# A change to a kernel

A Trainium2 kernel in Tile. Each change is traced through the code before it is run; then its result is given, and at the end why.

## The inputs

From the reference program:

~~~python
D_MODEL = 1024
BATCH = 1
SEQ = 256
DEPTH = 2
N_MIXERS = 2
BLOCK_Q = 128
DA_HEADS = 8
DA_HEAD_DIM = 64
SB_HEADS = 16
SB_HEAD_DIM = 64
REL_BUCKETS = 32
REL_MAX_DIST = 128
MOE_GROUPS = 4
MOE_EXPERTS_PER_GROUP = 8
MOE_TOP_K = 2
MOE_HIDDEN = 512
N_EXPERTS = MOE_GROUPS * MOE_EXPERTS_PER_GROUP
DEEPNORM_ALPHA = (2 * DEPTH) ** 0.25
DEEPNORM_BETA = (8 * DEPTH) ** -0.25
LN_EPS = 1e-5
RMS_EPS = 1e-6
NEG_INF = -1e30
N_DA_LAYERS = (DEPTH + 1) // 2
N_SB_LAYERS = DEPTH // 2
kernel_name = "hybrid_diffattn_stickbreak_hmoe_deepnorm"
~~~

The reference program's inputs, by name, type and shape:

~~~text
x: float32 [1, 256, 1024]
rel_table: float32 [32, 8]
da_wq: float32 [1, 1024, 1024]
da_wk: float32 [1, 1024, 1024]
da_wv: float32 [1, 1024, 1024]
da_wo: float32 [1, 1024, 1024]
da_lq1: float32 [1, 64]
da_lk1: float32 [1, 64]
da_lq2: float32 [1, 64]
da_lk2: float32 [1, 64]
da_subln_g: float32 [1, 128]
sb_wq: float32 [1, 1024, 1024]
sb_wk: float32 [1, 1024, 1024]
sb_wv: float32 [1, 1024, 1024]
sb_wo: float32 [1, 1024, 1024]
ln_mix_g: float32 [2, 1024]
ln_mix_b: float32 [2, 1024]
ln_ffn_g: float32 [2, 1024]
ln_ffn_b: float32 [2, 1024]
moe_w_group: float32 [2, 1024, 4]
moe_b_group: float32 [2, 4]
moe_w_expert: float32 [2, 1024, 32]
moe_b_expert: float32 [2, 32]
moe_w1: float32 [2, 32, 1024, 512]
moe_w3: float32 [2, 32, 1024, 512]
moe_w2: float32 [2, 32, 512, 1024]
~~~

## The kernel

This version passes the check below.

~~~python
import math
from contextlib import ExitStack
import concourse.bass as bass
import concourse.tile as tile
from concourse import mybir
from concourse._compat import with_exitstack
F32 = mybir.dt.float32
F32R = mybir.dt.float32r
BF = mybir.dt.bfloat16
I32 = mybir.dt.int32
AF = mybir.ActivationFunctionType
OP = mybir.AluOpType
AX = mybir.AxisListType
ET = mybir.EngineType
P = 128
D = 1024
S = 256
NT = S // P
KC = D // P
DEPTH = 2
N_EXP = 32
N_GRP = 4
EPG = 8
HID = 512
BUCKETS = 32
MAX_DIST = 128
ALPHA = (2 * DEPTH) ** 0.25
LAM_INIT = 0.8 - 0.6 * math.exp(0.0)
NEG = -1e30
CAP = 64
GRP = 256 // CAP
VEC = 384
RING = 12
@with_exitstack
def trunk(ctx: ExitStack, tc: tile.TileContext, a, out, dbg=None):
    nc = tc.nc
    ctx.enter_context(tc.manual_schedule())
    cp = ctx.enter_context(tc.tile_pool(name="cp", bufs=1))
    pS = ctx.enter_context(tc.tile_pool(name="pS", bufs=2, space=bass.MemoryType.PSUM))
    pA = ctx.enter_context(tc.tile_pool(name="pA", bufs=2, space=bass.MemoryType.PSUM))
    pY = ctx.enter_context(tc.tile_pool(name="pY", bufs=2, space=bass.MemoryType.PSUM))
    dr = ctx.enter_context(tc.tile_pool(name="dr", bufs=1, space=bass.MemoryType.DRAM))
    rg = ctx.enter_context(tc.tile_pool(name="rg", bufs=RING))
    def bankS():
        return pS.tile([P, 2, 512], F32, name="bS")
    def bankA():
        return pA.tile([P, 512], F32, name="bA")
    def bankY():
        return pY.tile([P, 512], F32, name="bY")
    stream = []
    def add_cols(w, h, i):
        v = w.rearrange("(k p) n -> p k n", p=P)
        stream.append((v[:, 4 * i:4 * i + 4, h * 512:(h + 1) * 512], 4, 512))
    for layer in range(DEPTH):
        pre = "da" if layer == 0 else "sb"
        for nm, h in (("_wq", 0), ("_wk", 0), ("_wq", 1), ("_wk", 1), ("_wv", 0), ("_wv", 1)):
            for i in range(2):
                add_cols(a[pre + nm][0], h, i)
        for i in range(2):
            for h in range(2):
                add_cols(a[pre + "_wo"][0], h, i)
        for e in range(N_EXP):
            v1 = a["moe_w1"][layer, e].rearrange("(k p) n -> p k n", p=P)
            v3 = a["moe_w3"][layer, e].rearrange("(k p) n -> p k n", p=P)
            v2 = a["moe_w2"][layer, e].rearrange("(c p) n -> p c n", p=P)
            for i in range(2):
                stream.append((v1[:, 4 * i:4 * i + 4], 4, 512))
                stream.append((v3[:, 4 * i:4 * i + 4], 4, 512))
            for i in range(2):
                stream.append((v2[:, 2 * i:2 * i + 2], 2, 1024))
    ring = {}
    state = {"issued": 0, "used": 0}
    def issue():
        n = state["issued"]
        if n == len(stream):
            return
        src, g, w = stream[n]
        t = rg.tile([P, 2048], F32, name="w").rearrange("p (g w) -> p g w", g=g)
        nc.sync.dma_start(t, src)
        ring[n] = t
        state["issued"] = n + 1
    def take(n):
        n0 = state["used"]
        state["used"] = n0 + n
        return [ring.pop(n0 + i) for i in range(n)]
    def refill(n):
        for _ in range(n):
            issue()
    tab = cp.tile([BUCKETS, 8], F32, name="tab")
    nc.sync.dma_start(tab, a["rel_table"])
    oneh0 = ctx.enter_context(tc.tile_pool(name="oneh", bufs=1))
    oneh = oneh0.tile([BUCKETS, VEC], F32, name="oneh")
    nc.sync.dma_start(oneh, a["c_bucket"])
    x = cp.tile([P, NT, D], F32, name="x")
    xv = a["x"][0].rearrange("(t p) d -> p t d", p=P)
    for t in range(NT):
        nc.sync.dma_start(x[:, t, :], xv[:, t, :])
    refill(4)
    jp = cp.tile([P, P], F32, name="jp")
    nc.gpsimd.iota(jp, pattern=[[1, P]], base=0, channel_multiplier=-1, allow_small_or_imprecise_dtypes=True)
    ident = cp.tile([P, P], F32, name="ident")
    nc.vector.tensor_scalar(ident, jp, 0.0, None, op0=OP.is_equal)
    identb = cp.tile([P, P], BF, name="identb")
    nc.vector.tensor_scalar(identb, jp, 0.0, None, op0=OP.is_equal)
    upb = cp.tile([P, P], BF, name="upb")
    nc.vector.tensor_scalar(upb, jp, 0.0, None, op0=OP.is_gt)
    oneb = cp.tile([P, P], BF, name="oneb")
    nc.vector.memset(oneb, 1.0)
    negu = cp.tile([P, P], F32, name="negu")
    nc.vector.tensor_scalar(negu, jp, 0.0, -1.0, op0=OP.is_le, op1=OP.mult)
    negone = cp.tile([P, P], F32, name="negone")
    nc.vector.memset(negone, -1.0)
    maskb = cp.tile([P, P], BF, name="maskb")
    nc.vector.tensor_scalar(maskb, jp, 0.0, NEG, op0=OP.is_le, op1=OP.mult)
    scaled = cp.tile([P, P], F32, name="scaled")
    nc.vector.tensor_scalar(scaled, ident, ALPHA, None, op0=OP.mult)
    io = cp.tile([P, 256], F32, name="io")
    nc.gpsimd.iota(io, pattern=[[1, 256]], base=1, channel_multiplier=0, allow_small_or_imprecise_dtypes=True)
    wt8 = cp.tile([P, 8], F32, name="wt8")
    nc.gpsimd.iota(wt8, pattern=[[-1, 8]], base=8, channel_multiplier=0, allow_small_or_imprecise_dtypes=True)
    flip = cp.tile([P, P], F32, name="flip")
    nc.gpsimd.iota(flip, pattern=[[1, P]], base=-(P - 1), channel_multiplier=1, allow_small_or_imprecise_dtypes=True)
    nc.vector.tensor_scalar(flip, flip, 0.0, None, op0=OP.is_equal)
    mhalf = cp.tile([P, 16], F32, name="mhalf")
    nc.vector.memset(mhalf, -0.5)
    wr = cp.tile([P, KC, 36], F32, name="wr")
    rb = cp.tile([P, 36], F32, name="rb")
    def row(ap, n):
        return bass.AP(tensor=ap.tensor, offset=ap.offset, ap=[[0, P], [1, n]])
    def load_layer(layer):
        nc.sync.dma_start(wr[:, :, 0:4], a["moe_w_group"][layer].rearrange("(k p) n -> p k n", p=P))
        nc.sync.dma_start(wr[:, :, 4:36], a["moe_w_expert"][layer].rearrange("(k p) n -> p k n", p=P))
        nc.sync.dma_start(rb[:, 0:4], row(a["moe_b_group"][layer], 4))
        nc.sync.dma_start(rb[:, 4:36], row(a["moe_b_expert"][layer], 32))
    def ln_stats(st, t, h, src):
        nc.vector.bn_stats(st[t][:, h, :], src)
    def ln_tiles():
        return [sm.tile([P, 2, 6], F32, name=f"st{t}") for t in range(NT)]
    def ln_scale(st, t):
        mv = sm.tile([P, 2], F32, name="mv")
        rs = sm.tile([P, 1], F32, name="rs")
        nc.vector.bn_aggr(mv, st[t])
        nc.vector.tensor_scalar(rs, mv[:, 1:2], 1e-5, None, op0=OP.add)
        nc.gpsimd.tensor_tensor(rs, rs, mhalf[:, 0:1], op=OP.pow)
        return mv, rs
    def ln_apply(t, src, mv, rs, gt):
        for h in range(2):
            c = slice(h * 512, (h + 1) * 512)
            nc.vector.scalar_tensor_tensor(x[:, t, c], src[h], mv[:, 0:1], gt[0][:, c], op0=OP.subtract, op1=OP.mult)
        z = x[:, t, :]
        nc.vector.scalar_tensor_tensor(z, z, rs, gt[1], op0=OP.mult, op1=OP.add)
    def halves(t):
        return [x[:, t, 0:512], x[:, t, 512:D]]
    sm = ctx.enter_context(tc.tile_pool(name="sm", bufs=2))
    def transpose_x(put):
        for t in range(NT):
            for k in range(0, KC, 4):
                ps = bankA()
                for kk in range(4):
                    nc.tensor.transpose(ps[:, kk * P:(kk + 1) * P], x[:, t, (k + kk) * P:(k + kk + 1) * P], ident)
                put(t, k, ps.rearrange("p (k n) -> p k n", k=4))
    def attention(layer, ph):
        def split(dh, dl, src, pool=False):
            (nc.vector.tensor_copy if pool else nc.scalar.copy)(dh, src)
            (nc.gpsimd if pool else nc.vector).tensor_tensor(dl, src, dh.bitcast(F32), op=OP.subtract)
        xh = ph.tile([P, KC, S], F32R, name="xh")
        xl = ph.tile([P, KC, S], F32R, name="xl")
        nc.scalar.preload_act_table_set("natural_log_exp_and_others")
        transpose_x(lambda t, k, ps: split(xh[:, k:k + 4, t * P:(t + 1) * P], xl[:, k:k + 4, t * P:(t + 1) * P], ps))
        oh, ol = {}, {}
        hold = {}
        def put_o(c, ps, scale=None):
            i = c // 4
            if c % 4 == 0:
                oh[i] = ph.tile([P, 4, S], F32R, name=("oh", "xh")[i])
                ol[i] = ph.tile([P, 4, S], F32R, name=("ol", "xl")[i])
            dh, dl = oh[i][:, c % 4, :], ol[i][:, c % 4, :]
            if scale is None:
                split(dh, dl, ps)
            else:
                nc.scalar.activation(dh, ps, AF.Copy, scale=scale)
                nc.vector.scalar_tensor_tensor(dl, ps, scale, dh.bitcast(F32), op0=OP.mult, op1=OP.subtract)
        npiece = [0]
        def piece():
            n = npiece[0]
            if n == 32:
                return None
            npiece[0] = n + 1
            if n % 2 == 0:
                hold["w"], = take(1)
            j = n % 2
            src = hold["w"][:, 2 * j:2 * j + 2, :]
            wh = ph.tile([P, 2, 512], F32R, name="wh", bufs=3)
            wl = ph.tile([P, 2, 512], F32R, name="wl", bufs=3)
            split(wh, wl, src, pool=n % 2 == 1)
            if j:
                refill(1)
            return wh, wl
        def proj_T(ps, k0, wh, wl):
            for cb in range(4):
                o = ps[cb // 2][:, (cb % 2) * 256:(cb % 2) * 256 + 256]
                cs = slice(cb * P, (cb + 1) * P)
                for kk in range(2):
                    k = k0 + kk
                    nc.tensor.matmul(o, wh[:, kk, cs], xh[:, k, :], start=k == 0 and cb % 2 == 0, stop=False,
                                     skip_group_check=True)
                    nc.tensor.matmul(o, wh[:, kk, cs], xl[:, k, :], start=False, stop=False, skip_group_check=True)
                    nc.tensor.matmul(o, wl[:, kk, cs], xh[:, k, :], start=False, stop=k == KC - 1,
                                     skip_group_check=True)
        def proj_N(ps, sh, sl, k0, c0, wh, wl):
            for t in range(NT):
                ts = slice(t * P, (t + 1) * P)
                for kk in range(2):
                    k = k0 + kk
                    c = c0 + kk
                    nc.tensor.matmul(ps[t], sh[:, c, ts], wh[:, kk, :], start=k == 0, stop=False)
                    nc.tensor.matmul(ps[t], sh[:, c, ts], wl[:, kk, :], start=False, stop=False)
                    nc.tensor.matmul(ps[t], sl[:, c, ts], wh[:, kk, :], start=False, stop=k == KC - 1)
        run = (diff_heads if layer == 0 else stick_heads)(ph, put_o)
        side = run.plan
        ahead = [piece(), piece()]
        acc = {}
        for u in range(32):
            ahead.append(piece())
            cur = ahead.pop(0)
            if u < 24:
                kind, q = divmod(u, 4)
                if q == 0:
                    ps = [bankA(), bankA()]
                if kind < 4:
                    proj_T(ps, 2 * q, *cur)
                else:
                    proj_N(ps, xh, xl, 2 * q, 2 * q, *cur)
                if q == 3:
                    if kind < 4:
                        d = ph.tile([P, 4, S], F32, name="qk"[kind % 2] + "T", bufs=2 - kind % 2)
                        for b in range(2):
                            sv = ps[b].rearrange("p (k n) -> p k n", k=2)
                            if kind % 2 == 0:
                                nc.scalar.mul(d[:, 2 * b:2 * b + 2, :], sv, 0.125)
                            else:
                                nc.vector.tensor_copy(d[:, 2 * b:2 * b + 2, :], sv)
                        (run.q, run.k)[kind % 2].append(d)
                    else:
                        v = ph.tile([P, NT, 512], F32, name="v")
                        nc.vector.tensor_copy(v[:, 0, :], ps[0])
                        nc.scalar.copy(v[:, 1, :], ps[1])
                        run.v.append(v)
            else:
                i, r = divmod(u - 24, 4)
                h, q = divmod(r, 2)
                if i == 0 and q == 0:
                    if h == 0:
                        acc[h] = [bankA(), bankA()]
                    else:
                        b2 = bankS()
                        acc[h] = [b2[:, 0], b2[:, 1]]
                proj_N(acc[h], oh[i], ol[i], 4 * i + 2 * q, 2 * q, *cur)
            if u == 24:
                gt = []
                for nm in ("ln_mix_g", "ln_mix_b"):
                    g = ph.tile([P, D], F32, name="qT", bufs=2)
                    nc.scalar.dma_start(g, row(a[nm][layer], D))
                    gt.append(g)
            for f, *args in side.get(u, []):
                f(*args)
            if u in (29, 31):
                h = (u - 29) // 2
                if h == 0:
                    st = ln_tiles()
                    sc = []
                for t in range(NT):
                    z = halves(t)[h]
                    nc.vector.scalar_tensor_tensor(z, z, ALPHA, acc[h][t], op0=OP.mult, op1=OP.add)
                    ln_stats(st, t, h, z)
                    if h:
                        sc.append(ln_scale(st, t))
                if h:
                    for t in range(NT):
                        ln_apply(t, halves(t), *sc[t], gt)
    class Heads:
        def __init__(self):
            self.q, self.k, self.v = [], [], []
    def diff_heads(ph, put_o):
        R = Heads()
        lq = ph.tile([P, 4, 64], F32, name="lq")
        for i, nm in enumerate(("da_lq1", "da_lk1", "da_lq2", "da_lk2")):
            nc.sync.dma_start(lq[:, i, :], row(a[nm], 64))
        sg = ph.tile([P, 1], F32, name="sg")
        nc.sync.dma_start(sg, a["da_subln_g"].rearrange("o p -> p o"))
        ps = bankY()
        nc.tensor.matmul(ps[0:8, 0:VEC], tab, oneh, start=True, stop=True)
        vec = ph.tile([8, VEC], F32, name="vec")
        nc.vector.tensor_copy(vec, ps[0:8, 0:VEC])
        nc.vector.memset(vec[:, S:], NEG)
        scr = dr.tile([8, VEC], F32, name="scr")
        nc.sync.dma_start(scr, vec)
        btr = []
        for i in range(2):
            br = ph.tile([P, 4, S], F32, name=("oh", "ol")[i])
            nc.sync.dma_start(br, bass.AP(tensor=scr.tensor, offset=scr.offset + 4 * i * VEC,
                                          ap=[[1, P], [VEC, 4], [1, S]]))
            btr.append(br)
        refill(RING - 4)
        load_layer(0)
        nlam = ph.tile([P, 1], F32, name="nlam")
        def prepare():
            pr = ph.tile([P, 2, 64], F32, name="pr")
            nc.vector.tensor_tensor(pr, lq[:, 0:4:2, :], lq[:, 1:4:2, :], op=OP.mult)
            ls = ph.tile([P, 2], F32, name="ls")
            nc.vector.reduce_sum(ls, pr, axis=AX.X)
            nc.scalar.activation(ls, ls, AF.Exp)
            nc.vector.tensor_tensor(nlam, ls[:, 1:2], ls[:, 0:1], op=OP.subtract)
            nc.vector.tensor_scalar(nlam, nlam, -LAM_INIT, None, op0=OP.add)
            nc.vector.tensor_scalar(sg, sg, 1.0 - LAM_INIT, None, op0=OP.mult)
        def bias(i):
            if i % 2 == 0:
                R.bt = ph.tile([P, 4, S], F32, name="bt")
            ps = bankY()
            nc.tensor.matmul(ps, flip, btr[i // 2][:, 2 * (i % 2):2 * (i % 2) + 2, :].rearrange("p h n -> p (h n)"),
                             start=True, stop=True)
            nc.scalar.copy(R.bt[:, 2 * (i % 2):2 * (i % 2) + 2, :], ps.rearrange("p (h n) -> p h n", h=2))
        cols = (slice(0, 128), slice(128, 384))
        bcol = (slice(128, 256), slice(0, 256))
        held = {}
        def s1(h):
            sc = bankS()
            qT, kT = R.q[h // 4], R.k[h // 4]
            for t in range(NT):
                for c in range(2):
                    pr_ = slice(c * 64, c * 64 + 64)
                    nc.tensor.matmul(sc[:, c, cols[t]], qT[pr_, h % 4, t * P:(t + 1) * P],
                                     kT[pr_, h % 4, 0:(t + 1) * P], start=True, stop=True)
            p = ph.tile([P, 2, VEC], F32, name="f3", bufs=2)
            mx = sm.tile([P, 2, NT], F32, name="mx")
            ss = sm.tile([P, 2, NT], F32, name="ss")
            for c in range(2):
                for t in range(NT):
                    nc.vector.tensor_tensor_reduce(p[:, c, cols[t]], sc[:, c, cols[t]], R.bt[:, h % 4, bcol[t]],
                                                   1.0, NEG, OP.add, OP.max, mx[:, c, t:t + 1])
            nc.vector.tensor_scalar(mx, mx, -1.0, None, op0=OP.mult)
            for c in range(2):
                for t in range(NT):
                    nc.scalar.activation(p[:, c, cols[t]], p[:, c, cols[t]], AF.Exp, bias=mx[:, c, t:t + 1],
                                         accum_out=ss[:, c, t:t + 1])
            held[h] = p, ss
        def s2(h):
            p, ss = held.pop(h)
            ri = sm.tile([P, 2, NT], F32, name="ri", bufs=6)
            cf = sm.tile([P, NT], F32, name="cf")
            nc.vector.reciprocal(ri, ss)
            nc.vector.scalar_tensor_tensor(cf, ss[:, 0, :], nlam, ri[:, 1, :], op0=OP.mult, op1=OP.mult)
            at = ph.tile([P, VEC], F32, name="at", bufs=3)
            for t in range(NT):
                nc.vector.scalar_tensor_tensor(at[:, cols[t]], p[:, 1, cols[t]], cf[:, t:t + 1], p[:, 0, cols[t]],
                                               op0=OP.mult, op1=OP.add)
            held[h] = at, ri
        def s3(h):
            at, ri = held.pop(h)
            ps = bankY()
            for b in range(3):
                nc.tensor.transpose(ps[:, b * P:(b + 1) * P], at[:, b * P:(b + 1) * P], ident)
            aT = ph.tile([P, VEC], F32, name="aT", bufs=5)
            nc.scalar.copy(aT, ps[:, 0:VEC])
            held[h] = aT, ri
        def s4(h):
            aT, ri = held.pop(h)
            v = R.v[h // 4]
            if h % 4 == 0:
                R.o = ph.tile([P, NT, 512], F32, name="o")
            po = bankY()
            hs = slice((h % 4) * P, (h % 4 + 1) * P)
            nc.tensor.matmul(po[:, 0:P], aT[:, 0:P], v[:, 0, hs], start=True, stop=True)
            nc.tensor.matmul(po[:, P:2 * P], aT[:, P:2 * P], v[:, 0, hs], start=True, stop=False)
            nc.tensor.matmul(po[:, P:2 * P], aT[:, 2 * P:3 * P], v[:, 1, hs], start=False, stop=True)
            nc.vector.tensor_tensor(R.o[:, :, hs], po[:, 0:256].rearrange("p (t n) -> p t n", t=NT),
                                    ri[:, 0, :, None].to_broadcast([P, NT, P]), op=OP.mult)
        def norm(t):
            ov = R.o[:, t, :].rearrange("p (h n) -> p h n", h=4)
            sq = ph.tile([P, 4, P], F32, name="f3", bufs=2)
            ms = sm.tile([P, 4], F32, name="ms")
            nc.scalar.activation(sq, ov, AF.Square)
            nc.vector.reduce_sum(ms, sq, axis=AX.X)
            nc.vector.tensor_scalar(ms, ms, 1.0 / P, 1e-6, op0=OP.mult, op1=OP.add)
            nc.gpsimd.tensor_tensor(ms, ms, mhalf[:, 0:4], op=OP.pow)
            nc.vector.tensor_tensor(ov, ov, ms[:, :, None].to_broadcast([P, 4, P]), op=OP.mult)
        def turn(h):
            ps = bankY()
            for t in range(NT):
                nc.tensor.transpose(ps[:, t * P:(t + 1) * P], R.o[:, t, (h % 4) * P:(h % 4 + 1) * P], ident)
            put_o(h, ps[:, 0:256], sg)
        R.plan = {u: [] for u in range(32)}
        for u, f, *args in (
                (4, prepare), (5, bias, 0), (6, bias, 1), (15, bias, 2), (15, bias, 3),
                (8, s1, 0), (9, s1, 1), (10, s2, 0), (11, s1, 2), (11, s2, 1), (11, s3, 0), (12, s3, 1), (13, s1, 3),
                (13, s2, 2), (14, s3, 2), (15, s2, 3), (16, s1, 4), (16, s3, 3), (17, s1, 5), (18, s2, 4), (19, s1, 6),
                (19, s2, 5), (20, s4, 0), (20, s4, 1), (20, s4, 2), (20, s4, 3), (20, s1, 7), (20, s3, 4), (21, s2, 6),
                (21, norm, 0), (21, s3, 5), (22, s2, 7), (22, norm, 1), (22, s3, 6), (23, turn, 0), (23, turn, 1),
                (23, turn, 2), (23, turn, 3), (23, s3, 7), (24, s4, 4), (24, s4, 5), (24, s4, 6), (24, s4, 7),
                (25, norm, 0), (25, norm, 1), (27, turn, 4), (27, turn, 5), (27, turn, 6), (27, turn, 7)):
            R.plan[u].append((f,) + tuple(args))
        return R
    def stick_heads(ph, put_o):
        R = Heads()
        held = {}
        def l1(c):
            zs = bankS()
            qT, kT = R.q[c // 4], R.k[c // 4]
            for b in range(2):
                for j in range(2):
                    hr = slice(j * 64, j * 64 + 64)
                    o = zs[:, j, 0:256] if b == 0 else zs[:, j, 256:384]
                    nc.tensor.matmul(o, kT[hr, c % 4, b * P:(b + 1) * P], qT[hr, c % 4, b * P:S], start=b == 0,
                                     stop=False, skip_group_check=True)
            for j in range(2):
                nc.tensor.matmul(zs[:, j, 0:P], identb, maskb, start=False, stop=False, skip_group_check=True)
                nc.tensor.matmul(zs[:, j, 256:384], identb, maskb, start=False, stop=False, skip_group_check=True)
            l = ph.tile([P, 2, VEC], F32, name="l", bufs=2)
            nc.scalar.activation(l, zs[:, :, 0:VEC], AF.Abs)
            nc.scalar.activation(l, l, AF.Exp, scale=-1.0)
            nc.scalar.activation(l, l, AF.Ln, bias=1.0)
            held[c] = zs, l
        def l2(c):
            zs, l = held[c]
            nc.vector.scalar_tensor_tensor(l, zs[:, :, 0:VEC], 0.0, l, op0=OP.max, op1=OP.add)
        def l3(c):
            zs, sps = held.pop(c)
            for j in range(2):
                z, sp = zs[:, j], sps[:, j]
                nc.tensor.matmul(z[:, 0:256], negu, sp[:, 0:256], start=False, stop=False, skip_group_check=True)
                nc.tensor.matmul(z[:, 256:384], negu, sp[:, 256:384], start=False, stop=False, skip_group_check=True)
                nc.tensor.matmul(z[:, P:256], negone, sp[:, 256:384], start=False, stop=True, skip_group_check=True)
            w = ph.tile([P, 2, VEC], F32, name="wt", bufs=5)
            nc.scalar.activation(w, zs[:, :, 0:VEC], AF.Exp)
            held[c] = w
        def l4(c):
            ws = held.pop(c)
            v = R.v[c // 4]
            ps = bankY()
            for b in range(2):
                for j in range(2):
                    hc = slice((c % 4) * P + j * 64, (c % 4) * P + j * 64 + 64)
                    o = ps[j * 64:(j + 1) * 64, b * P:256]
                    nc.tensor.matmul(o, v[:, b, hc], ws[:, j, 0:256] if b == 0 else ws[:, j, 256:384],
                                     start=b == 0, stop=b == 1, skip_group_check=True)
            put_o(c, ps[:, 0:256])
        R.plan = {u: [] for u in range(32)}
        for c in range(8):
            R.plan[8 + 2 * c].append((l1, c))
            R.plan[10 + 2 * c] += [(l2, c), (l3, c)]
        for u, c in ((20, 0), (20, 1), (21, 2), (21, 3), (24, 4), (24, 5), (25, 6), (26, 7)):
            R.plan[u].append((l4, c))
        return R
    def moe(layer, ph):
        xT = ph.tile([P, KC, S], F32, name="xg", bufs=2)
        transpose_x(lambda t, k, ps: (nc.scalar.copy if k else nc.vector.tensor_copy)(
            xT[:, k:k + 4, t * P:(t + 1) * P], ps))
        xh = ph.tile([P, NT, D], F32R, name="xh")
        xl = ph.tile([P, NT, D], F32R, name="xl")
        for t in range(NT):
            nc.scalar.copy(xh[:, t, :], x[:, t, :])
            nc.gpsimd.tensor_tensor(xl[:, t, :], x[:, t, :], xh[:, t, :].bitcast(F32), op=OP.subtract)
        ps = bankY()
        for t in range(NT):
            for k in range(KC):
                nc.tensor.matmul(ps[:, t * 36:(t + 1) * 36], xT[:, k, t * P:(t + 1) * P], wr[:, k, :],
                                 start=k == 0, stop=k == KC - 1)
        lg = ph.tile([P, NT, 36], F32, name="lg")
        nc.vector.tensor_tensor(lg, ps[:, 0:72].rearrange("p (t n) -> p t n", t=NT),
                                rb[:, None, :].to_broadcast([P, NT, 36]), op=OP.add)
        def sml(n, nm, dt=F32):
            return ph.tile([P, NT, n], dt, name=nm)
        def first_max(src, n, nm):
            m = sml(1, nm + "m")
            nc.vector.reduce_max(m, src, axis=AX.X)
            h = sml(n, nm + "h")
            nc.vector.tensor_tensor(h, src, m.to_broadcast([P, NT, n]), op=OP.is_equal)
            nc.vector.tensor_tensor(h, h, wt8[:, None, 8 - n:].to_broadcast([P, NT, n]), op=OP.mult)
            m2 = sml(1, nm + "n")
            nc.vector.reduce_max(m2, h, axis=AX.X)
            nc.vector.tensor_tensor(h, h, m2.to_broadcast([P, NT, n]), op=OP.is_equal)
            return m, h
        gm, gh = first_max(lg[:, :, 0:4], 4, "g")
        tmp = ph.tile([P, NT, N_GRP, EPG], F32, name="tmp")
        ghb = gh[:, :, :, None].to_broadcast([P, NT, N_GRP, EPG])
        nc.vector.tensor_tensor(tmp, lg[:, :, 4:36].rearrange("p t (g e) -> p t g e", g=N_GRP), ghb, op=OP.mult)
        sel = sml(EPG, "sel")
        nc.vector.reduce_sum(sel, tmp.rearrange("p t g e -> p t e g"), axis=AX.X)
        m1, h1 = first_max(sel, 8, "a")
        nc.vector.scalar_tensor_tensor(sel, h1, NEG, sel, op0=OP.mult, op1=OP.add)
        m2, h2 = first_max(sel, 8, "b")
        m8 = sml(8, "m8")
        nc.vector.tensor_tensor(m8, h1, h2, op=OP.add)
        mk = ph.tile([P, NT, N_GRP, EPG], BF, name="mk")
        nc.vector.tensor_tensor(mk, ghb, m8[:, :, None, :].to_broadcast([P, NT, N_GRP, EPG]), op=OP.mult)
        mk = mk.rearrange("p t g e -> p t (g e)")
        ps = bankY()
        nc.tensor.matmul(ps[:, 0:32], upb, mk[:, 0, :], start=True, stop=True)
        nc.tensor.matmul(ps[:, 32:64], oneb, mk[:, 0, :], start=True, stop=False)
        nc.tensor.matmul(ps[:, 32:64], upb, mk[:, 1, :], start=False, stop=True)
        nc.tensor.matmul(ps[:, 64:96], oneb, mk[:, 0, :], start=True, stop=False)
        nc.tensor.matmul(ps[:, 64:96], oneb, mk[:, 1, :], start=False, stop=True)
        pos = sml(N_EXP, "pos")
        nc.vector.scalar_tensor_tensor(pos, ps[:, 0:64].rearrange("p (t e) -> p t e", t=NT), 1.0, mk,
                                       op0=OP.add, op1=OP.mult)
        cnt = ph.tile([1, N_EXP], I32, name="cnt")
        gate = ph.tile([P, NT, N_GRP, EPG], F32, name="gate")
        def finish_gates():
            nc.vector.tensor_copy(cnt, ps[0:1, 64:96])
            ge = sml(4, "ge")
            nc.vector.tensor_tensor(ge, lg[:, :, 0:4], gm.to_broadcast([P, NT, 4]), op=OP.subtract)
            ex = sml(1, "ex")
            nc.vector.tensor_tensor(ex, m2, m1, op=OP.subtract)
            nc.scalar.activation(ge, ge, AF.Exp)
            nc.scalar.activation(ex, ex, AF.Exp)
            nc.scalar.preload_act_table_set("silu_and_others")
            gs = sml(1, "gs")
            nc.vector.reduce_sum(gs, ge, axis=AX.X)
            den = sml(1, "den")
            nc.vector.scalar_tensor_tensor(den, ex, 1.0, gs, op0=OP.add, op1=OP.mult)
            w1 = sml(1, "w1")
            nc.vector.reciprocal(w1, den)
            w2 = sml(1, "w2")
            nc.vector.tensor_tensor(w2, ex, w1, op=OP.mult)
            g8 = sml(8, "g8")
            g8b = sml(8, "g8b")
            nc.vector.tensor_tensor(g8, h1, w1.to_broadcast([P, NT, 8]), op=OP.mult)
            nc.vector.tensor_tensor(g8b, h2, w2.to_broadcast([P, NT, 8]), op=OP.mult)
            nc.vector.tensor_tensor(g8, g8, g8b, op=OP.add)
            nc.vector.tensor_tensor(gate, ghb, g8[:, :, None, :].to_broadcast([P, NT, N_GRP, EPG]), op=OP.mult)
        acc = []
        for t in range(NT):
            b2 = bankS()
            acc.append([b2[:, 0], b2[:, 1]])
        def gather(g):
            oh = ph.tile([P, NT, GRP, CAP], F32R, name="oh", bufs=2)
            for t in range(NT):
                nc.vector.tensor_tensor(oh[:, t], io[:, None, 0:CAP].to_broadcast([P, GRP, CAP]),
                                        pos[:, t, g * GRP:(g + 1) * GRP, None].to_broadcast([P, GRP, CAP]),
                                        op=OP.is_equal)
            xg = ph.tile([P, KC, GRP * CAP], F32, name="xg", bufs=2)
            for k in range(0, KC, 2):
                ps = bankA()
                for kk in range(2):
                    c = slice((k + kk) * P, (k + kk + 1) * P)
                    n = 0
                    for t in range(NT):
                        for part in (xh, xl):
                            nc.tensor.matmul(ps[:, kk * 256:kk * 256 + 256], part[:, t, c],
                                             oh[:, t].rearrange("p e c -> p (e c)"), start=n == 0, stop=n == 3)
                            n += 1
                (nc.scalar.copy if k % 4 else nc.vector.tensor_copy)(
                    xg[:, k:k + 2, :], ps.rearrange("p (k n) -> p k n", k=2))
            return xg
        def combine(gT, yh, yl, last=False):
            for t in range(NT):
                for h in range(2):
                    c = slice(h * 512, (h + 1) * 512)
                    nc.tensor.matmul(acc[t][h], gT[:, t * P:(t + 1) * P], yh[:, c], start=False, stop=False,
                                     skip_group_check=True)
                    nc.tensor.matmul(acc[t][h], gT[:, t * P:(t + 1) * P], yl[:, c], start=False, stop=last,
                                     skip_group_check=True)
        def gates(e, ids, tag):
            rep = list(ids.shape[1:])
            gg = ph.tile([P, NT] + rep, F32, name="gg" + tag, bufs=1 if tag else 2)
            for t in range(NT):
                nc.vector.tensor_scalar(gg[:, t], ids, pos[:, t, e:e + 1], None, op0=OP.is_equal)
            ps = bankA()
            for t in range(NT):
                g = gg[:, t] if len(rep) == 1 else gg[:, t].rearrange("p a b -> p (a b)")
                nc.tensor.transpose(ps[:, t * P:(t + 1) * P], g, ident)
            for t in range(NT):
                g = gg[:, t] if len(rep) == 1 else gg[:, t].rearrange("p a b -> p (a b)")
                nc.tensor.matmul(ps[:, S:S + 1], g, gate[:, t, e:e + 1], start=t == 0, stop=t == NT - 1)
            gT = ph.tile([P, S], F32R, name="gT" + tag, bufs=1 if tag else 2)
            nc.scalar.copy(gT, ps[:, 0:S])
            gs = ph.tile([P, 1], F32, name="gv" + tag, bufs=1 if tag else 2)
            nc.vector.tensor_copy(gs, ps[:, S:S + 1])
            return gT, gs
        def narrow(e, xs, ids, C, w1, w3, w2, fill, tag, between=None):
            nt = P // C
            W = 2 * HID // nt
            nch = W // P
            ps = bankA()
            for k in range(KC):
                for j in range(nt):
                    w = (w1, w3)[2 * j // nt][k // 4]
                    j2 = j % (nt // 2)
                    nc.tensor.matmul(ps[j * C:(j + 1) * C, 0:W], xs(k), w[:, k % 4, j2 * W:(j2 + 1) * W],
                                     start=k == 0, stop=k == KC - 1, skip_group_check=True, tile_position=(0, j * C))
            u = ph.tile([P, W], F32, name="u" + tag)
            nc.vector.tensor_copy(u[:, 0:256], ps[:, 0:256])
            if W > 256:
                nc.scalar.copy(u[:, 256:W], ps[:, 256:W])
            gT, gs = gates(e, ids[:, None, :].to_broadcast([P, nt, C]), tag)
            if between is not None:
                between()
            ps = bankA()
            for c in range(nch):
                nc.tensor.transpose(ps[:, c * P:(c + 1) * P], u[:, c * P:(c + 1) * P], ident)
            pv = ps[:, 0:W].rearrange("p (c n) -> p c n", c=nch)
            fill()
            s = ph.tile([P, nch, 64], F32, name="s" + tag)
            nc.scalar.activation(s, pv[:, :, 0:64], AF.Silu)
            hT = ph.tile([P, nt // 2, nch, C], F32, name="hT" + tag)
            for h in range(nt // 2):
                nc.vector.tensor_tensor(hT[:, h], s[:, :, h * C:(h + 1) * C], pv[:, :, 64 + h * C:64 + (h + 1) * C],
                                        op=OP.mult)
            hT = hT.rearrange("p h c n -> p (h c) n")
            yt = "m" if tag else ""
            yh = ph.tile([P, D], F32R, name="yh" + yt)
            yl = ph.tile([P, D], F32R, name="yl" + yt)
            per = 4 // nt
            for h in range(2):
                ps = bankY()
                c = slice(h * 512, (h + 1) * 512)
                for i in range(per):
                    for j in range(nt):
                        m = j * per + i
                        nc.tensor.matmul(ps[j * C:(j + 1) * C, :], hT[:, m], w2[m // 2][:, m % 2, c],
                                         start=i == 0, stop=i == per - 1, skip_group_check=True,
                                         tile_position=(0, j * C))
                nc.scalar.activation(yh[:, c], ps, AF.Copy, scale=gs)
                nc.vector.scalar_tensor_tensor(yl[:, c], ps, gs, yh[:, c].bitcast(F32), op0=OP.mult, op1=OP.subtract)
            return gT, yh, yl
        def gather_over(e, ids, n, tag):
            oh = ph.tile([P, NT, n], F32, name="oh" + tag)
            for t in range(NT):
                nc.vector.tensor_scalar(oh[:, t], ids, pos[:, t, e:e + 1], None, op0=OP.is_equal)
            xg = ph.tile([P, KC, n], F32, name="xg" + tag)
            g = min(KC, 512 // n)
            for k in range(0, KC, g):
                ps = bankA()
                for kk in range(g):
                    for t in range(NT):
                        nc.tensor.matmul(ps[:, kk * n:(kk + 1) * n], x[:, t, (k + kk) * P:(k + kk + 1) * P],
                                         oh[:, t], start=t == 0, stop=t == NT - 1)
                (nc.scalar.copy if k else nc.vector.tensor_copy)(
                    xg[:, k:k + g, :], ps[:, 0:g * n].rearrange("p (k n) -> p k n", k=g))
            return xg
        def more(e, b0, C, w1, w3, w2):
            ids = io[:, b0:b0 + C]
            tag = f"m{C}"
            xg = gather_over(e, ids, C, tag)
            combine(*narrow(e, lambda k: xg[:, k, :], ids, C, w1, w3, w2, lambda: None, tag))
        xg = gather(0)
        finish_gates()
        gate = gate.rearrange("p t g e -> p t (g e)")
        if dbg:
            dbg(f"gate{layer}", gate)
            dbg(f"pos{layer}", pos)
        gt = []
        rows = ph.tile([P, D], F32, name="rows")
        for i, nm in enumerate(("ln_ffn_g", "ln_ffn_b")):
            nc.scalar.dma_start(rows[32 * i:32 * i + 1, :], a[nm][layer:layer + 1, :])
            g = ph.tile([P, D], F32, name="gb", bufs=2)
            nc.gpsimd.partition_broadcast(g, rows[32 * i:32 * i + 1, :], channels=P)
            gt.append(g)
        if layer + 1 < DEPTH:
            load_layer(layer + 1)
        pend = None
        for e in range(N_EXP):
            if e and e % GRP == 0:
                xg = nxt
            w = take(6)
            w1, w3, w2 = (w[0], w[2]), (w[1], w[3]), (w[4], w[5])
            def fill():
                if pend is not None:
                    combine(*pend)
            es = slice((e % GRP) * CAP, (e % GRP + 1) * CAP)
            def overflow():
                n = nc.values_load(cnt[0:1, e:e + 1], engines=[ET.PE, ET.Activation, ET.DVE], min_val=0, max_val=S)
                with tc.If(n > 64):
                    more(e, 64, 64, w1, w3, w2)
                    with tc.If(n > 128):
                        more(e, 128, 64, w1, w3, w2)
                        with tc.If(n > 192):
                            more(e, 192, 64, w1, w3, w2)
            if e == 0:
                for t in range(NT):
                    for h in range(2):
                        nc.tensor.matmul(acc[t][h], scaled, x[:, t, h * 512:(h + 1) * 512], start=True, stop=False,
                                         skip_group_check=True)
            pend = narrow(e, lambda k: xg[:, k, es], io[:, 0:CAP], CAP, w1, w3, w2, fill, "", overflow)
            refill(6)
            if e % GRP == GRP - 2 and e + 2 < N_EXP:
                nxt = gather(e // GRP + 1)
        combine(*pend, last=True)
        st = ln_tiles()
        sc = []
        for t in range(NT):
            for h in range(2):
                ln_stats(st, t, h, acc[t][h])
            sc.append(ln_scale(st, t))
        for t in range(NT):
            ln_apply(t, acc[t], *sc[t], gt)
    for layer in range(DEPTH):
        with tc.tile_pool(name=f"at{layer}", bufs=1) as ph:
            attention(layer, ph)
        if dbg:
            dbg(f"mix{layer}", x)
        with tc.tile_pool(name=f"moe{layer}", bufs=1) as ph:
            moe(layer, ph)
        if dbg:
            dbg(f"ffn{layer}", x)
    ov = out[0].rearrange("(t p) d -> p t d", p=P)
    for t in range(NT):
        nc.sync.dma_start(ov[:, t, :], x[:, t, :])
_INS = ["x", "rel_table", "da_wq", "da_wk", "da_wv", "da_wo", "da_lq1", "da_lk1", "da_lq2", "da_lk2", "da_subln_g",
        "sb_wq", "sb_wk", "sb_wv", "sb_wo", "ln_mix_g", "ln_mix_b", "ln_ffn_g", "ln_ffn_b",
        "moe_w_group", "moe_b_group", "moe_w_expert", "moe_b_expert", "moe_w1", "moe_w3", "moe_w2"]
def _buckets():
    import numpy as np
    n = np.maximum(255 - np.arange(VEC), 0)
    exact = BUCKETS // 2
    big = exact + (np.log(np.maximum(n, 1).astype(np.float32) / exact) / math.log(MAX_DIST / exact)
                   * (BUCKETS - exact)).astype(np.int32)
    b = np.where(n < exact, n, np.minimum(big, BUCKETS - 1))
    return (np.arange(BUCKETS)[:, None] == b[None, :]).astype(np.float32)
def _build(inputs, dbg_make=None):
    import numpy as _np
    import concourse.bacc as _bacc
    import concourse.tile as _tile
    from concourse import mybir as _mybir
    nc = _bacc.Bacc("TRN2", target_bir_lowering=False, num_devices=1)
    arrays, args = {}, {}
    for name in _INS + ["c_bucket"]:
        a = _buckets() if name == "c_bucket" else _np.ascontiguousarray(inputs[name])
        arrays[f"in_{name}_dram"] = a
        args[name] = nc.dram_tensor(f"in_{name}_dram", a.shape, _mybir.dt.from_np(a.dtype), kind="ExternalInput").ap()
    out = nc.dram_tensor("out_0_dram", (1, S, D), F32, kind="ExternalOutput").ap()
    with _tile.TileContext(nc) as tc:
        trunk(tc, args, out, dbg_make(nc) if dbg_make else None)
    return nc, arrays
def kernel(**inputs):
    from concourse.bass_utils import run_bass_kernel_spmd as _run
    nc, arrays = _build(inputs)
    r = _run(nc, [arrays], core_ids=[0])
    return r.results[0]["out_0_dram"]
~~~

## The check

Each version is built for the chip and then run in the instruction-level simulator with its race detector on. The run must end, and the outputs must be finite and agree with the reference within bounds. A version can fail by a data race, a semaphore race, a deadlock, NaN or inf, wrong values, a read of memory that it has not written, or a refusal by the build. The simulator fills memory that was never written with NaN and refuses most reads of bytes that still belong to an earlier tile. Tile gives a tile its slot at its first write; tiles of one tag take their slots in the order in which the code first writes them, while other ready work may be reordered; a deadlock over slots is found when the kernel is built. The race detector takes semaphore waits and drains, with what follows from them, as order. Queue order serves between TensorE's matmuls and transposes, except in the row-tile case below; on another engine it does not order a compute instruction's write after an earlier compute instruction's read, whatever the distance. It also counts as data races, when nothing orders them, two engines on one PSUM bank and 32-partition quadrant, reads included; two matmuls from different row tiles of one tiling mode into one bank and quadrant; and two Pool instructions in which different Q7 cores both read or both write the same 16 partitions, the cores being counted from each operand's start partition. A wait on an engine's compute instruction covers its earlier compute instructions. Most reads of SBUF or PSUM bytes last written under another tensor's name are refused, padding included.

## Change 1, to the kernel above

~~~diff
--- before.py
+++ after.py
@@ -539,7 +539,8 @@
                                         pos[:, t, g * GRP:(g + 1) * GRP, None].to_broadcast([P, GRP, CAP]),
                                         op=OP.is_equal)
             xg = ph.tile([P, KC, GRP * CAP], F32, name="xg", bufs=2)
-            for k in range(0, KC, 2):
+            def step(i):
+                k = 2 * i
                 ps = bankA()
                 for kk in range(2):
                     c = slice((k + kk) * P, (k + kk + 1) * P)
@@ -549,9 +550,9 @@
                             nc.tensor.matmul(ps[:, kk * 256:kk * 256 + 256], part[:, t, c],
                                              oh[:, t].rearrange("p e c -> p (e c)"), start=n == 0, stop=n == 3)
                             n += 1
-                (nc.scalar.copy if k % 4 else nc.vector.tensor_copy)(
+                (nc.scalar.copy if i % 2 else nc.vector.tensor_copy)(
                     xg[:, k:k + 2, :], ps.rearrange("p (k n) -> p k n", k=2))
-            return xg
+            return xg, step
         def combine(gT, yh, yl, last=False):
             for t in range(NT):
                 for h in range(2):
@@ -560,18 +561,19 @@
                                      skip_group_check=True)
                     nc.tensor.matmul(acc[t][h], gT[:, t * P:(t + 1) * P], yl[:, c], start=False, stop=last,
                                      skip_group_check=True)
-        def gates(e, ids, tag):
-            rep = list(ids.shape[1:])
-            gg = ph.tile([P, NT] + rep, F32, name="gg" + tag, bufs=1 if tag else 2)
-            for t in range(NT):
-                nc.vector.tensor_scalar(gg[:, t], ids, pos[:, t, e:e + 1], None, op0=OP.is_equal)
-            ps = bankA()
-            for t in range(NT):
-                g = gg[:, t] if len(rep) == 1 else gg[:, t].rearrange("p a b -> p (a b)")
-                nc.tensor.transpose(ps[:, t * P:(t + 1) * P], g, ident)
-            for t in range(NT):
-                g = gg[:, t] if len(rep) == 1 else gg[:, t].rearrange("p a b -> p (a b)")
-                nc.tensor.matmul(ps[:, S:S + 1], g, gate[:, t, e:e + 1], start=t == 0, stop=t == NT - 1)
+        def marks(e, ids, tag):
+            n = ids.shape[1]
+            gg = ph.tile([P, NT, P // n, n], F32, name="gg" + tag, bufs=1 if tag else 2)
+            for t in range(NT):
+                nc.vector.tensor_scalar(gg[:, t], ids[:, None, :].to_broadcast([P, P // n, n]), pos[:, t, e:e + 1],
+                                        None, op0=OP.is_equal)
+            return gg.rearrange("p t a b -> p t (a b)")
+        def gates(e, gg, tag, bank):
+            ps = bank()
+            for t in range(NT):
+                nc.tensor.transpose(ps[:, t * P:(t + 1) * P], gg[:, t], ident)
+            for t in range(NT):
+                nc.tensor.matmul(ps[:, S:S + 1], gg[:, t], gate[:, t, e:e + 1], start=t == 0, stop=t == NT - 1)
             gT = ph.tile([P, S], F32R, name="gT" + tag, bufs=1 if tag else 2)
             nc.scalar.copy(gT, ps[:, 0:S])
             gs = ph.tile([P, 1], F32, name="gv" + tag, bufs=1 if tag else 2)
@@ -581,21 +583,23 @@
             nt = P // C
             W = 2 * HID // nt
             nch = W // P
-            ps = bankA()
+            bank = bankY if tag else bankA
+            gg = marks(e, ids, tag)
+            ps = bank()
             for k in range(KC):
                 for j in range(nt):
                     w = (w1, w3)[2 * j // nt][k // 4]
                     j2 = j % (nt // 2)
                     nc.tensor.matmul(ps[j * C:(j + 1) * C, 0:W], xs(k), w[:, k % 4, j2 * W:(j2 + 1) * W],
                                      start=k == 0, stop=k == KC - 1, skip_group_check=True, tile_position=(0, j * C))
+            if between is not None:
+                between()
             u = ph.tile([P, W], F32, name="u" + tag)
             nc.vector.tensor_copy(u[:, 0:256], ps[:, 0:256])
             if W > 256:
                 nc.scalar.copy(u[:, 256:W], ps[:, 256:W])
-            gT, gs = gates(e, ids[:, None, :].to_broadcast([P, nt, C]), tag)
-            if between is not None:
-                between()
-            ps = bankA()
+            gT, gs = gates(e, gg, tag, bank)
+            ps = bank()
             for c in range(nch):
                 nc.tensor.transpose(ps[:, c * P:(c + 1) * P], u[:, c * P:(c + 1) * P], ident)
             pv = ps[:, 0:W].rearrange("p (c n) -> p c n", c=nch)
@@ -630,7 +634,7 @@
             xg = ph.tile([P, KC, n], F32, name="xg" + tag)
             g = min(KC, 512 // n)
             for k in range(0, KC, g):
-                ps = bankA()
+                ps = bankY()
                 for kk in range(g):
                     for t in range(NT):
                         nc.tensor.matmul(ps[:, kk * n:(kk + 1) * n], x[:, t, (k + kk) * P:(k + kk + 1) * P],
@@ -643,7 +647,9 @@
             tag = f"m{C}"
             xg = gather_over(e, ids, C, tag)
             combine(*narrow(e, lambda k: xg[:, k, :], ids, C, w1, w3, w2, lambda: None, tag))
-        xg = gather(0)
+        xg, step = gather(0)
+        for i in range(4):
+            step(i)
         finish_gates()
         gate = gate.rearrange("p t g e -> p t (g e)")
         if dbg:
@@ -660,8 +666,11 @@
             load_layer(layer + 1)
         pend = None
         for e in range(N_EXP):
-            if e and e % GRP == 0:
-                xg = nxt
+            if e % GRP == 0:
+                if e:
+                    xg = nxt
+                if e + GRP < N_EXP:
+                    nxt, step = gather(e // GRP + 1)
             w = take(6)
             w1, w3, w2 = (w[0], w[2]), (w[1], w[3]), (w[4], w[5])
             def fill():
@@ -683,8 +692,8 @@
                                          skip_group_check=True)
             pend = narrow(e, lambda k: xg[:, k, es], io[:, 0:CAP], CAP, w1, w3, w2, fill, "", overflow)
             refill(6)
-            if e % GRP == GRP - 2 and e + 2 < N_EXP:
-                nxt = gather(e // GRP + 1)
+            if e // GRP + 1 < N_EXP // GRP:
+                step(e % GRP)
         combine(*pend, last=True)
         st = ln_tiles()
         sc = []
~~~

### Trace

1. Hunks in order.
- `gather`: the k loop becomes `step(i)`, k = 2i; tags "oh", "xg" (bufs=2), PSUM tag bA; returns `xg, step`.
- Copy engine chosen by `i % 2` instead of `k % 4`.
- `marks` split from `gates`; tag "gg" shape [P, NT, P//n, n]; `gates` takes `bank`.
- `narrow`: `bank = bankY if tag else bankA`; `marks` moved to the top; `between()` moved between the first matmuls and the `u` copies; tags bA, bY, "gg", "u".
- `gather_over`: bA becomes bY.
- `gather(0)` followed by four `step(i)`, before `finish_gates()`.
- Loop head: `gather(e // GRP + 1)` at `e % GRP == 0`; tags "oh", "xg".
- Loop tail: `step(e % GRP)` once per expert.

2. Steps of the gather. GRP = 256/64 = 4, KC = 8. i = 0..3 gives k = 0, 2, 4, 6; `k % 4` was 0, 2, 0, 2 and `i % 2` is 0, 1, 0, 1, so the engines are unchanged. Does every group get filled before use? Group 0: four steps before the loop. e = 0: `gather(1)`, steps 0..3 at the ends of e = 0..3. e = 4: `xg = nxt`, then `gather(2)`. e = 24: 28 < 32, `gather(7)`, and 24//4+1 = 7 < 8, so steps run for e = 24..27. e = 28: `xg = nxt`; 32 < 32 is false, and 8 < 8 is false, so no stale `step` runs. All eight k chunks are written before `xg[:, k, es]` is read. `step` closes over its own `xg` and `oh` inside `gather`.

3. Slots of "xg" and "oh". Tag "xg" sees xT, xg0, xg1, and so on, with two slots. xg1 is first written at the end of e = 0 and needs xT's slot; xT's last reader is the router matmul. xg2 is first written at the end of e = 4 and needs xg0's slot, last read in e = 3. "oh": oh1 is written at e = 0 while oh0's steps are all traced; oh2 at e = 4 takes oh0's slot, and oh1's last read is `step(3)` at e = 3. Two live at most in both tags; no cycle.

4. `marks`. With `ids = io[:, 0:CAP]`, n = 64 and gg is [128, 2, 2, 64], as before with rep = [2, 64]. After the rearrange `gg[:, t]` is [128, 128], a legal transpose input and stationary operand. Same bytes, same fp32 dtype, same DVE instruction. It reads `pos` and `io`, both written before the loop. Tag "gg" has two slots; the main gg stays live across the `If`, while the overflow path uses "ggm64", a different tag. Closed.

5. bA in the main path, two slots. Per expert, first writes in order: A1 (w1/w3 matmuls), A2 (`gates`), A3 (transposes of `u`), A4 (`step`). A1 is now open across `between()`: written before the `If`, read after by `tensor_copy(u[:, 0:256], ...)` and `scalar.copy(u[:, 256:W], ...)`. Does anything in the `If` need bA or clear A1's written bits? `more` passes tag "m64", so `narrow`, `gates` and `gather_over` all take bY; `combine` writes `acc` in bS. A1's group is complete at k = 7 and a live tile has its own bank. A2 takes the slot of the previous A4, released by its copy into `xg`. A3 needs A1, released by the `u` copies that A3's transposes depend on anyway. A4 needs A2, released by the `gT` and `gs` copies. The next A1 needs A3, released after Silu and the `hT` multiply. The chain only points backwards.

6. bY inside the `If`, two slots. Before the first `If`: the router `ps` is read into `lg`; the count `ps` is last read by `tensor_copy(cnt, ps[0:1, 64:96])` in `finish_gates`. Between them and that call stand only `gather(0)` and its steps, on bA. In later experts the two bY tiles of the main `narrow` are last read by `activation(yh...)` and the `yl` op of expert e−1, traced before the `If` of expert e. So both slots have finished their readers in program order.
In `more` with n = 64: g = min(8, 8) = 8, one tile Y1 of 512 columns, copied to "xgm64". Y2: first matmuls, read by the `u` copies. Y3: `gates`, needs Y1's slot, free after its copy, on which Y2's matmuls already depend. Y4: transposes, needs Y2's slot, free after the `u` copies. Y5 (h = 0) needs Y3's slot, free after `gT` and `gs` are copied to SBUF. Y6 (h = 1) needs Y4's slot, free after Silu and `hT`, which Y5's matmuls already read. Is `gs` a PSUM view that would hold Y3 longer? It is `ph.tile([P, 1])`, in SBUF. Never more than two are needed. The nested `If`s repeat the sequence after Y5 and Y6 are read, with "yhm", "ylm" consumed by `combine`.

7. Accumulation in the moved bY tiles. In `gather_over` each kk group runs t = 0 with `start`, then t = 1, before the next kk starts. The Trainium skill, "PSUM — Partial Sum Buffer", states that a first matmul clears written bits over the bank and the quadrants it writes, not the data, so finished column groups keep their values. The j = 0 and j = 1 groups of `narrow` lie in partitions 0–63 and 64–127, different quadrants. The bank's tag changes nothing here.

8. Two engines on one bank. The `u` copies read one tile from DVE and ACT, and in `gates` ACT and DVE read one tile; Tile serialises same-bank pairs of two engines within a tensor. `step`'s copy reads A4 while TensorE may write the next A1, another live tile and so another bank.

9. Order of `acc`. The e == 0 block with `start=True` is traced before `narrow`, so before `between()` and any `combine`. Now the overflow `combine` of expert e comes before `fill()` adds expert e−1, where it also stood earlier (`between()` preceded `fill()`). All are `start=False` sums; `last=True` remains final.

10. Tiles shared across the `If`. Main tags "u", "s", "hT", "gT", "gv" differ from the "m64" ones; "yh" differs from "yhm". `pend` holds "gT" of e−1 (two slots) until `fill()`; `gates` of e takes the other slot. The weights `w1, w3, w2` stay live until the w2 matmuls of the main `narrow`, and `refill(6)` follows, so the ring slots are not reused early. `cnt` and `gate` are written in `finish_gates`; `gates` reads `gate` after the rearrange rebinding, the first call being inside the loop.

11. Space. No new tags or sizes in SBUF; PSUM stays at 4 + 2 + 2 = 8 banks.

12. Weighing. No certain fault appears. The possible one is a build-time slot deadlock around the `If`, since bY slots are now claimed inside it; step 6 shows each slot's previous readers traced earlier with no dependence on the `If`. How the scheduler treats releases at block edges is not in the printed lines. The riskiest new access is A1 read after the `If`; it is closed by `bank = bankY if tag else bankA` together with `ps = bankY()` in `gather_over`. The forecast is a pass.

Verdict before the run: it passes the check (chance of passing: 82 in 100).

### Result

The version passed the check.

## Why change 1 passed

A near version deadlocked:

~~~text
DeadlockException: Deadlock detected!
Tile w_1889 (needed by I-1890, InstDMACopy from kernel.py::79) is waiting for a slot of tag 'w' (without tag= or offset=, a tile's tag is its name) of pool 'rg' (bufs=12); all of that tag's slots are held by w_1037, w_1111, w_1203, w_1252, w_1308, w_435, w_515, w_597, w_696, w_784, w_872, w_930.
Tile bA_1593 (needed by I-1588, BassTileConditionalBlock from kernel.py::681) is waiting for a slot of tag 'bA' (without tag= or offset=, a tile's tag is its name) of pool 'pA' (bufs=2); only 1 of that tag's slots is held (by bA_1559), but this control-flow block can't start until as many are free as its body uses.
[cut]
~~~

From that version to this one:

~~~diff
--- before.py
+++ after.py
@@ -569,6 +569,6 @@
                                         None, op0=OP.is_equal)
             return gg.rearrange("p t a b -> p t (a b)")
-        def gates(e, gg, tag):
-            ps = bankA()
+        def gates(e, gg, tag, bank):
+            ps = bank()
             for t in range(NT):
                 nc.tensor.transpose(ps[:, t * P:(t + 1) * P], gg[:, t], ident)
@@ -584,6 +584,7 @@
             W = 2 * HID // nt
             nch = W // P
+            bank = bankY if tag else bankA
             gg = marks(e, ids, tag)
-            ps = bankA()
+            ps = bank()
             for k in range(KC):
                 for j in range(nt):
@@ -598,6 +599,6 @@
             if W > 256:
                 nc.scalar.copy(u[:, 256:W], ps[:, 256:W])
-            gT, gs = gates(e, gg, tag)
-            ps = bankA()
+            gT, gs = gates(e, gg, tag, bank)
+            ps = bank()
             for c in range(nch):
                 nc.tensor.transpose(ps[:, c * P:(c + 1) * P], u[:, c * P:(c + 1) * P], ident)
@@ -634,5 +635,5 @@
             g = min(KC, 512 // n)
             for k in range(0, KC, g):
-                ps = bankA()
+                ps = bankY()
                 for kk in range(g):
                     for t in range(NT):
~~~

The riskiest place is the move of `between()` to between the w1/w3 matmuls and the `u` copies. The main path's first `ps` in `narrow` then holds one of the two "bA" slots of `pA` (bufs=2) across `tc.If(n > 64)`; its readers `tensor_copy(u[:, 0:256], ps[:, 0:256])` and `scalar.copy(u[:, 256:W], ...)` come after the block.

The deciding rule comes from the near version's message: a control-flow block "can't start until as many are free as its body uses". There `more` still drew "bA" through `ps = bankA()` in `gather_over`, `narrow` and `gates`. One slot was held by bA_1559, which by the code is that main `ps`, the only "bA" tile written before the block whose release waits for copies behind it, so bA_1593 for I-1588 never got its slot. The `rg` wait of w_1889 likely follows, since `w1, w3, w2` stay live until after the block. The build gives no program.

Here `bank = bankY if tag else bankA`, `gates(e, gg, tag, bank)` and `ps = bankY()` in `gather_over` take the whole body off "bA". Both "bY" slots are free at entry: their last readers, `tensor_copy(cnt, ...)` or the previous expert's `yh`/`yl` ops, precede the `If`. In the kernel before the change, `between()` ran after the `u`, `gT` and `gs` copies, so both "bA" tiles had finished. A chip run: not run.

The trace in hindsight. Steps 5 and 6 decided it: step 5 found A1 live across the `If` and the body off "bA"; step 6 found both "bY" tiles read out before the block. Three steps are false in part, none changing the outcome. The slot chain of step 5 fails for the last experts: no A4 exists for e = 28..31, so from e = 29 A1 needs the previous A2 and A2 the previous A3, which still points backwards. Step 10 keeps `w1` and `w3` live until the w2 matmuls, but their last readers are inside the `If`. Step 12 says "bY" slots are now claimed inside the `If`, but the overflow `narrow` already drew `bankY()` there for its w2 matmuls before the change. Step 6 counted slots tile by tile inside the body, and step 12 left the handling of block edges open as unprinted builder behaviour. The near version's message supplies the rule: for a tag whose tiles in the body are all first written there, like "bA" in that version, the block needs free at entry as many slots as its body uses. The pass settles, for this build, that "bY" meets it at every `If`, nested ones included.

To carry over. When a `tc.If` block is moved to a point where a pool tile is still live across it, list every tag its body draws and check that enough slots of each are free at entry; a tile released only after the block holds its slot throughout.
